# A change to a kernel

A Trainium2 kernel in Tile for eight cores. Each change is traced through the code before it is run; then its result is given, and at the end why.

## The inputs

From the reference program:

~~~python
D_MODEL = 1024
BATCH = 1
SEQ = 256
DEPTH = 1
GRID_W = 64
CTX_LEN = 256
W_CONV = 1024
CONV_K = 31
W_LRU = 1024
LRU_HEADS = 8
LRU_HEAD_DIM = W_LRU // LRU_HEADS
LRU_CONV_K = 4
LRU_C = 8.0
N_GROUPS = 4
EXPERTS_PER_GROUP = 4
N_EXPERTS = N_GROUPS * EXPERTS_PER_GROUP
TOP_K_IN_GROUP = 2
D_EXPERT = 512
EPS = 1e-6
SPLITS = (W_CONV, 2 * W_CONV, 2 * W_CONV + W_LRU, 2 * W_CONV + 2 * W_LRU, 2 * W_CONV + 2 * W_LRU + D_MODEL)
REC0 = 2 * W_CONV + W_LRU
REC1 = 2 * W_CONV + 2 * W_LRU
IN_COLS = 2 * W_CONV + 2 * W_LRU + 2 * D_MODEL
kernel_name = "hybrid_conformer_rglru_hmoe_prefix_block"
~~~

The reference program's inputs, by name, type and shape, before any split over the cores:

~~~text
x: bfloat16 [1, 256, 1024]
c: bfloat16 [1, 1024]
ctx: bfloat16 [1, 256, 1024]
c_ctx: bfloat16 [1024]
w_ada: bfloat16 [1, 1024, 6144]
b_ada: bfloat16 [1, 6144]
g_mix: bfloat16 [1, 1024]
w_in: bfloat16 [1, 1024, 6144]
b_in: bfloat16 [1, 6144]
conv_w: bfloat16 [1, 31, 1024]
conv_b: bfloat16 [1, 1024]
ln_g: bfloat16 [1, 1024]
ln_b: bfloat16 [1, 1024]
w_pa: bfloat16 [1, 1024, 1024]
lru_conv_w: bfloat16 [1, 4, 1024]
lru_conv_b: bfloat16 [1, 1024]
w_r_f: bfloat16 [1, 8, 128, 128]
b_r_f: bfloat16 [1, 8, 128]
w_i_f: bfloat16 [1, 8, 128, 128]
b_i_f: bfloat16 [1, 8, 128]
lam_f: bfloat16 [1, 1024]
w_r_b: bfloat16 [1, 8, 128, 128]
b_r_b: bfloat16 [1, 8, 128]
w_i_b: bfloat16 [1, 8, 128, 128]
b_i_b: bfloat16 [1, 8, 128]
lam_b: bfloat16 [1, 1024]
w_pb: bfloat16 [1, 1024, 1024]
w_o: bfloat16 [1, 1024, 1024]
g_ffn: bfloat16 [1, 1024]
w_grp: bfloat16 [1, 1024, 4]
b_grp: bfloat16 [1, 4]
w_er: bfloat16 [1, 1024, 16]
b_er: bfloat16 [1, 16]
w_gate: bfloat16 [1, 16, 1024, 512]
w_up: bfloat16 [1, 16, 1024, 512]
w_down: bfloat16 [1, 16, 512, 1024]
g_final: bfloat16 [1024]
~~~

## The kernel

This version passes the check below.

~~~python
from concourse import mybir
import concourse.bass as bass
DT = mybir.dt
F32, F16, BF16 = DT.float32, DT.float16, DT.bfloat16
ACT = mybir.ActivationFunctionType
OP = mybir.AluOpType
AX = mybir.AxisListType
ALL = ("core_a", "core_b", "hbm")
G8 = [list(range(8))]
C = 96
EPS = 1e-6
def input_shard_spec():
    own = {
        "conv_w": (None, None, ALL),
        "conv_b": (None, ALL),
        "ln_g": (None, ALL),
        "ln_b": (None, ALL),
        "w_pa": (None, None, ALL),
        "lru_conv_w": (None, None, ALL),
        "lru_conv_b": (None, ALL),
        "lam_f": (None, ALL),
        "lam_b": (None, ALL),
        "w_pb": (None, None, ALL),
        "w_o": (None, None, ALL),
        "w_grp": (None, ALL, None),
        "w_er": (None, ALL, None),
        "w_gate": (None, ALL, None, None),
        "w_up": (None, ALL, None, None),
        "w_down": (None, ALL, None, None),
    }
    for s in ("r", "i"):
        for d in ("f", "b"):
            own[f"w_{s}_{d}"] = (None, ALL, None, None)
            own[f"b_{s}_{d}"] = (None, ALL, None)
    return own
def kernel(tc, ins, outs):
    with tc.sbuf_pool(name="sb", bufs=1) as sb, tc.psum_pool(name="ps", bufs=8) as pp:
        with tc.manual_schedule():
            build(tc, ins, outs[0], sb, pp)
def build(tc, ins, out, sb, pp):
    nc = tc.nc
    V, S, T, PL = nc.vector, nc.scalar, nc.tensor, nc.gpsimd
    def t(shape, dt, name, tag=None):
        return sb.tile(shape, dt, name=name, tag=tag or name)
    def bank(name, shape=(128, 512), dt=F32):
        return pp.tile(list(shape), dt, name=name, tag="bank")
    def load(dst, src, after=None, q=nc.sync):
        d = q.dma_start(out=dst, in_=src)
        if after is not None:
            tc.add_manual_dep(d.ins, after.ins.name, mybir.DependencyInfo(mybir.DependencyClass.Sync, mybir.DependencyReason.DATA), reason="keeps the queues free for the exchange")
        return d
    cc_sb = t([128, 2, 8], BF16, "cc_sb")
    pr1 = t([56, 128], BF16, "pr1")
    prA = t([42, 128], BF16, "prA")
    prB = t([2, 128], BF16, "prB")
    prC = t([4, 128], BF16, "prC")
    xin = t([128, 4, 1024], BF16, "xin")
    dact = t([128, 4], F32, "dact")
    eps_t = t([128, 1], F32, "eps_t")
    wm = t([128, 512], F16, "wm")
    V.memset(eps_t[:], EPS)
    V.memset(wm[:], 0.0)
    load(cc_sb[:, 0, :], ins["c"][0].rearrange("(p k) -> p k", k=8))
    load(cc_sb[:, 1, :], ins["c_ctx"][:].rearrange("(p k) -> p k", k=8), q=S)
    S.activation(dact[:, 0:1], eps_t[:], ACT.Tanh)
    def load_x(b, q=nc.sync):
        load(xin[:, b, :], (ins["ctx"] if b < 2 else ins["x"])[0, (b % 2) * 128:(b % 2) * 128 + 128, :], q=q)
    load_x(0, S)
    pid = nc.partition_id()
    wada = ins["w_ada"][0].rearrange("(p k) c -> p k c", k=8)
    wa1 = t([128, 8, 256], BF16, "wa1")
    load(wa1[:], wada[:, :, bass.ds(pid * 256, 256)])
    load(prB[0:1, :], ins["lam_f"][:], q=S)
    load(prB[1:2, :], ins["lam_b"][:], q=S)
    load(pr1[0:48, :], ins["b_ada"][0].rearrange("(r c) -> r c", c=128), q=S)
    load_x(1, S)
    load_x(2)
    load_x(3)
    win = ins["w_in"][0].rearrange("(k p) c -> p k c", p=128)
    w_in = [t([128, 8, 128], BF16, f"win{j}") for j in range(6)]
    wa2 = t([128, 8, 512], BF16, "wa2")
    pr3 = t([19, 128], BF16, "pr3")
    xo = t([128, 2, 128], BF16, "xo")
    wr16 = t([128, 20], BF16, "wr16")
    br = t([1, 20], BF16, "br")
    wg_lru = t([128, 4, 128], BF16, "wg_lru")
    wp = {n: t([128, 8, 128], BF16, n) for n in ("w_pb", "w_pa", "w_o")}
    wgt = [t([128, 8, 512], BF16, f"w_gate{e}") for e in range(2)]
    wup = [t([128, 8, 512], BF16, f"w_up{e}") for e in range(2)]
    wdn = [t([128, 4, 1024], BF16, f"wdn{e}") for e in range(2)]
    def load_win(j, after=None):
        load(w_in[j][:], win[:, :, bass.ds(pid * 128 + j * 1024, 128)], after)
    def load_expert(n, e, after=None):
        w = {"w_gate": wgt, "w_up": wup, "w_down": wdn}[n][e]
        load(w[:], ins[n][0, e].rearrange("(k p) f -> p k f", p=128), after)
    a1r = t([128, 8, 4], F32, "a1r")
    a2r = t([128, 8, 4], F32, "a2r")
    lbr = t([128, 8, 20], F32, "lbr")
    st2r = t([128, 8, 4], F32, "st2r")
    y_all = t([128, 8, 256], F16, "y_all")
    s_all = t([128, 8, 256], F16, "s_all")
    m_all = t([128, 8, 256], F16, "m_all")
    st5r = t([128, 8, 42], F32, "st5r")
    xs_all = t([128, 8, 256], F16, "xs_all")
    xres = t([128, 8, 32], F32, "xres")
    r6 = t([128, 8, 256], F16, "r6")
    r6b = t([128, 8, 256], F16, "r6b")
    jr = t([128, 8, 4], F32, "jr")
    o_q = [t([128, 8, 256], BF16, f"o{q}") for q in range(4)]
    dsts = [a1r, a2r, lbr, st2r, y_all, s_all, m_all, st5r, xs_all, xres, r6, r6b, jr, *o_q]
    with tc.collective(replica_groups=G8, shared_outs=[d[:] for d in dsts], sems=len(dsts)) as cc:
        sem = {id(d): s for d, s in zip(dsts, cc.sems)}
        def gather(dst, src, a2a=False, rows=(0, 128)):
            kw = dict(rearrange="R p S f -> S p R f") if a2a else dict(repeat="R p f -> S p R f")
            d = dst[rows[0]:rows[1]]
            inc = cc.remote_dma_broadcast_einops(d, src, remote_sem=sem[id(dst)], **kw)
            cc.wait_inc(sem[id(dst)], inc, acquire=[d])
        ones32 = t([128, 128], F32, "ones32")
        V.memset(ones32[:], 1.0)
        id32 = t([128, 128], F32, "id32")
        PL.memset(id32[:], 0.0)
        PL.affine_select(out=id32[:], in_=id32[:], compare_op=OP.not_equal, fill=1.0, base=0, pattern=[[-1, 128]], channel_multiplier=1)
        load(pr1[48:56, :], ins["g_mix"][0].rearrange("(r c) -> r c", c=128), q=PL)
        load(prA[0:31, :], ins["conv_w"][0], q=PL)
        load(prA[31:35, :], ins["lru_conv_w"][0], q=PL)
        load(prA[36:42, :], ins["b_in"][0].rearrange("(j c) -> j c", j=6)[:, bass.ds(pid * 128, 128)], q=PL)
        load(prA[35:36, :], ins["lru_conv_b"][:], q=PL)
        for i, n in enumerate(("b_r_f", "b_i_f", "b_r_b", "b_i_b")):
            load(prC[i:i + 1, :], ins[n][0], q=PL)
        id16 = t([128, 128], F16, "id16")
        V.tensor_copy(id16[:], id32[:])
        idb = t([128, 128], BF16, "idb")
        V.tensor_copy(idb[:], id32[:])
        ones16 = t([128, 128], F16, "ones16")
        V.memset(ones16[:], 1.0)
        inv16 = t([128, 1], F16, "inv16")
        V.memset(inv16[:], 1.0 / 1024)
        quarter = t([128, 1], F32, "quarter")
        V.memset(quarter[:], 0.25)
        xrp = t([128, 2, 259], F16, "xrp")
        V.memset(xrp[:, :, 0:2], 0.0)
        V.memset(xrp[:, :, 258:259], 0.0)
        zp = t([128, 4, 94], F16, "zp")
        V.memset(zp[:, :, 0:15], 0.0)
        V.memset(zp[:, :, 79:94], 0.0)
        wbank = bank("wbank")
        def warm(n):
            for _ in range(n):
                T.matmul(wbank[:], wm[:, 0:128], wm[:], start=True, stop=True)
        cf = t([128, 2, 8], F32, "cf")
        V.tensor_scalar(cf[:], cc_sb[:], scalar1=0.5, scalar2=None, op0=OP.mult)
        cth = t([128, 2, 8], F32, "cth")
        S.activation(cth[:], cf[:], ACT.Tanh)
        sc16 = t([128, 8, 2], F16, "sc16")
        V.scalar_tensor_tensor(sc16[:].rearrange("p k v -> p v k"), cth[:], 1.0, cf[:], op0=OP.add, op1=OP.mult)
        ss = t([128, 5], F32, "ss")
        rs = t([128, 4], F32, "rs")
        rl = t([128, 4], F32, "rl")
        dr = t([128, 4, 128], F16, "dr")
        junk = t([128, 2, 1024], F16, "junk")
        def sq_act(b, lo, hi, col):
            S.activation(junk[:, 0, lo:hi], xin[:, b, lo:hi], ACT.Square, accum_out=ss[:, col:col + 1])
        def sq_dve(b, lo, hi, col):
            V.scalar_tensor_tensor(junk[:, 1, lo:hi], xin[:, b, lo:hi], 1.0, xin[:, b, lo:hi], op0=OP.mult, op1=OP.mult, accum_out=ss[:, col:col + 1])
        ptp = bank("ptp", (128, 1024), BF16)
        warm(4)
        T.transpose(ptp[:, 0:2], prB[:], idb[0:2, 0:2])
        warm(6)
        ptB = t([128, 2], F32, "ptB")
        V.tensor_copy(ptB[:], ptp[:, 0:2])
        sq_dve(1, 0, 1024, 1)
        sq_act(0, 0, 1024, 0)
        lab = t([128, 2], F32, "lab")
        S.activation(lab[:], ptB[:], ACT.Abs)
        lex = t([128, 2], F32, "lex")
        S.activation(lex[:], lab[:], ACT.Exp, scale=-1.0)
        S.activation(dact[:, 1:2], lex[:, 0:1], ACT.Sqrt)
        pa1 = bank("pa1")
        for b in range(2):
            for k in range(8):
                T.matmul(pa1[:, 2 * b:2 * b + 2], wa1[:, k, b * 128:b * 128 + 128], sc16[:, k, :], start=(k == 0), stop=(k == 7))
        a1s = t([128, 4], F32, "a1s")
        e1 = V.tensor_copy(a1s[:], pa1[:, 0:4])
        gather(a1r, a1s[:])
        for j in (3, 1, 0):
            load_win(j, e1)
        for i, n in enumerate(("w_r_f", "w_i_f", "w_r_b", "w_i_b")):
            load(wg_lru[:, i, :], ins[n][0, 0])
        load_win(2)
        load(pr3[0:8, :], ins["g_ffn"][0].rearrange("(r c) -> r c", c=128))
        load(pr3[8:16, :], ins["g_final"][:].rearrange("(r c) -> r c", c=128))
        load(pr3[16:17, :], ins["conv_b"][:])
        load(pr3[17:18, :], ins["ln_g"][:])
        load(pr3[18:19, :], ins["ln_b"][:])
        load_win(4)
        load_win(5)
        for n in ("w_pb", "w_pa", "w_o"):
            load(wp[n][:], ins[n][0].rearrange("(k p) c -> p k c", p=128))
        load(xo[:], ins["x"][0].rearrange("(b p) d -> p b d", p=128)[:, :, bass.ds(pid * 128, 128)])
        load(wr16[:, 0:4], ins["w_grp"][0])
        load(wr16[:, 4:20], ins["w_er"][0])
        load(br[:, 0:4], ins["b_grp"][:])
        load(br[:, 4:20], ins["b_er"][:])
        T.transpose(ptp[:, 128:184], pr1[:], idb[0:56, 0:56])
        pt1 = t([128, 56], F32, "pt1")
        V.tensor_copy(pt1[:], ptp[:, 128:184])
        S.activation(rl[:, 0:2], ss[:, 0:2], ACT.Sqrt, bias=eps_t[:], scale=1.0 / 1024)
        V.reciprocal(rs[:, 0:2], rl[:, 0:2])
        for b in range(2):
            V.tensor_scalar(dr[:, b, :], id16[:], scalar1=rs[:, b:b + 1], scalar2=None, op0=OP.mult)
        sq_act(2, 0, 1024, 2)
        sq_dve(3, 0, 512, 3)
        sq_act(3, 512, 1024, 4)
        V.tensor_add(ss[:, 3:4], ss[:, 3:4], ss[:, 4:5])
        S.activation(rl[:, 2:4], ss[:, 2:4], ACT.Sqrt, bias=eps_t[:], scale=1.0 / 1024)
        V.reciprocal(rs[:, 2:4], rl[:, 2:4])
        a1 = t([128, 16, 2], F32, "a1")
        V.tensor_add(a1[:], a1r[:].rearrange("p r (b v) -> p (r b) v", v=2), pt1[:, 0:16].unsqueeze(2).broadcast_to([128, 16, 2]))
        g1 = t([128, 8, 2], F32, "g1")
        V.scalar_tensor_tensor(g1[:], a1[:, 8:16, :], 1.0, pt1[:, 48:56].unsqueeze(2).broadcast_to([128, 8, 2]), op0=OP.add, op1=OP.mult)
        for b in (2, 3):
            V.tensor_scalar(dr[:, b, :], id16[:], scalar1=rs[:, b:b + 1], scalar2=None, op0=OP.mult)
        warm(2)
        hx = t([128, 8, 512], F16, "hx")
        for q in range(2):
            v = 1 - q
            lo = 256 * q
            for kk in range(4):
                tp = bank(f"tp{q}{kk}", (128, 2, 256))
                for k2 in range(2):
                    k = kk * 2 + k2
                    for b in range(2):
                        T.matmul(tp[:, k2, b * 128:b * 128 + 128], xin[:, 2 * q + b, k * 128:k * 128 + 128], dr[:, 2 * q + b, :], start=True, stop=True)
                for k in (kk * 2, kk * 2 + 1):
                    if kk % 2 == 0:
                        S.activation(hx[:, k, lo:lo + 256], tp[:, k % 2, :], ACT.Identity, bias=a1[:, k, v:v + 1], scale=g1[:, k, v:v + 1])
                    else:
                        V.tensor_scalar(hx[:, k, lo:lo + 256], tp[:, k % 2, :], scalar1=g1[:, k, v:v + 1], scalar2=a1[:, k, v:v + 1], op0=OP.mult, op1=OP.add)
            if q == 0:
                pts = bank("pts", (128, 1024), BF16)
                T.transpose(pts[:, 0:42], prA[:], idb[0:42, 0:42])
                T.transpose(pts[:, 128:132], prC[:], idb[0:4, 0:4])
                ptA = t([128, 42], F32, "ptA")
                V.tensor_copy(ptA[:], pts[:, 0:42])
                ptAh = t([128, 42], F32, "ptAh")
                V.tensor_scalar(ptAh[:], ptA[:], scalar1=0.5, scalar2=None, op0=OP.mult)
        def pcol(i, half=False):
            return (ptAh if half else ptA)[:, i:i + 1]
        dg = t([128, 35, 128], BF16, "dg")
        for lo_, hi_ in ((31, 35), (0, 8), (8, 16), (16, 24), (24, 31)):
            PL.tensor_tensor(out=dg[:, lo_:hi_, :], in0=idb[:].unsqueeze(1).broadcast_to([128, hi_ - lo_, 128]), in1=ptA[:, lo_:hi_].unsqueeze(2).broadcast_to([128, hi_ - lo_, 128]), op=OP.mult)
        lln = t([128, 2], F32, "lln")
        S.activation(lln[:], lex[:], ACT.Ln, bias=ones32[:, 0:1])
        S.activation(dact[:, 2:3], lln[:, 0:1], ACT.Tanh)
        def proj(j, lo, n, ps):
            for k in range(8):
                T.matmul(ps, w_in[j][:, k, :], hx[:, k, lo:lo + n], start=(k == 0), stop=(k == 7))
        pxr, pxc = [bank("pxr0"), bank("pxr1")], []
        xc = t([128, 512], F16, "xc")
        pv = bank("pv")
        thv = t([128, 256], F32, "thv")
        for h in range(2):
            proj(3, 256 * h, 256, pxr[h][:, 0:256])
            V.tensor_scalar(xrp[:, h, 2:258], pxr[h][:, 0:256], scalar1=pcol(39), scalar2=None, op0=OP.add)
        proj(1, 256, 256, pv[:, 0:256])
        S.activation(thv[:], pv[:, 0:256], ACT.Tanh, bias=pcol(37, True), scale=0.5)
        for h in range(2):
            pxc.append(bank(f"pxc{h}"))
            for i in range(4):
                T.matmul(pxc[h][:, 0:256], dg[:, 31 + i, :], xrp[:, h, i:i + 256], start=(i == 0), stop=(i == 3))
            V.tensor_scalar(xc[:, 256 * h:256 * h + 256], pxc[h][:, 0:256], scalar1=pcol(35), scalar2=None, op0=OP.add)
        ptCh = t([128, 4], F32, "ptCh")
        V.tensor_scalar(ptCh[:], pts[:, 128:132], scalar1=0.5, scalar2=None, op0=OP.mult)
        lmx = t([128, 2], F32, "lmx")
        V.tensor_scalar(lmx[:], ptB[:], scalar1=-1.0, scalar2=0.0, op0=OP.mult, op1=OP.max)
        sp = t([128, 2], F32, "sp")
        V.tensor_add(sp[:], lmx[:], lln[:])
        m4 = t([128, 2], F32, "m4")
        V.tensor_scalar(m4[:], sp[:], scalar1=-4.0, scalar2=None, op0=OP.mult)
        pu = bank("pu")
        proj(0, 256, 256, pu[:, 0:256])
        th, a_, bx, e2, sq = {}, {}, {}, {}, {}
        def gate(i):
            pg = bank(f"pg{i}")
            T.matmul(pg[:], wg_lru[:, i, :], xc[:], start=True, stop=True)
            th[i] = t([128, 512], F32, f"th{i}")
            S.activation(th[i][:], pg[:], ACT.Tanh, bias=ptCh[:, i:i + 1], scale=0.5)
        def a_of(d):
            a_[d] = t([128, 512], F32, f"a{d}")
            S.activation(a_[d][:], th[2 * d][:], ACT.Exp, bias=m4[:, d:d + 1], scale=m4[:, d:d + 1])
        def e2_of(d):
            e2[d] = t([128, 512], F32, f"e2{d}")
            PL.tensor_mul(e2[d][:], a_[d][:], a_[d][:])
        def bx_of(d):
            bx[d] = t([128, 512], F32, f"bx{d}")
            V.scalar_tensor_tensor(bx[d][:], th[2 * d + 1][:], 1.0, xc[:], op0=OP.add, op1=OP.mult)
        uh = t([128, 256], F32, "uh")
        V.tensor_scalar(uh[:], pu[:, 0:256], scalar1=0.5, scalar2=pcol(36, True), op0=OP.mult, op1=OP.add)
        V.scalar_tensor_tensor(zp[:, :, 15:79], thv[:].rearrange("p (r n) -> p r n", r=4), 1.0, uh[:].rearrange("p (r n) -> p r n", r=4), op0=OP.add, op1=OP.mult)
        gate(0)
        a_of(0)
        e2_of(0)
        gate(1)
        py = bank("py")
        yg = t([128, 256], F32, "yg")
        y2 = t([128, 256], F32, "y2")
        y3 = t([128, 256], F32, "y3")
        gate(2)
        a_of(1)
        e2_of(1)
        gate(3)
        proj(2, 256, 256, py[:, 0:256])
        pp3 = bank("pp3", (128, 1024), BF16)
        T.transpose(pp3[:, 0:19], pr3[:], idb[0:19, 0:19])
        V.tensor_scalar(yg[:], py[:, 0:256], scalar1=pcol(38), scalar2=None, op0=OP.add)
        V.tensor_mul(y2[:], yg[:], yg[:])
        V.scalar_tensor_tensor(y3[:], y2[:], 1.0 / 0.044715, yg[:], op0=OP.add, op1=OP.mult)
        bx_of(0)
        thy = t([128, 256], F32, "thy")
        S.activation(thy[:], y3[:], ACT.Tanh, scale=0.7978845608028654 * 0.044715)
        S.activation(dact[:, 3:4], thy[:, 0:1], ACT.Sqrt, bias=eps_t[:], scale=0.0)
        bx_of(1)
        pt3 = t([128, 19], F32, "pt3")
        V.tensor_copy(pt3[:], pp3[:, 0:19])
        pt3h = t([128, 3], F32, "pt3h")
        V.tensor_scalar(pt3h[:], pt3[:, 16:19], scalar1=0.5, scalar2=None, op0=OP.mult)
        dlg = t([128, 128], F16, "dlg")
        V.tensor_scalar(dlg[:], id16[:], scalar1=pt3h[:, 1:2], scalar2=None, op0=OP.mult)
        gy = t([128, 256], F32, "gy")
        V.scalar_tensor_tensor(gy[:], thy[:], 1.0, yg[:], op0=OP.add, op1=OP.mult)
        pz = bank("pz")
        for i in range(31):
            T.matmul(pz[:, 0:256].rearrange("p (r n) -> p r n", r=4), dg[:, i, :], zp[:, :, i:i + 64], start=(i == 0), stop=(i == 30))
        zc = t([128, 256], F16, "zc")
        V.tensor_scalar(zc[:], pz[:, 0:256], scalar1=pt3[:, 16:17], scalar2=None, op0=OP.add)
        zq = t([128, 256], BF16, "zq")
        V.tensor_mul(zq[:], zc[:], zc[:])
        for d in range(2):
            sq[d] = e2[d]
            S.activation(sq[d][:], e2[d][:], ACT.Sqrt, bias=quarter[:], scale=-0.25)
        pst = bank("pst")
        for b in range(2):
            T.matmul(pst[:, b:b + 1], zc[:, b * 128:b * 128 + 128], inv16[:], start=True, stop=True)
        for b in range(2):
            T.matmul(pst[:, 2 + b:3 + b], zq[:, b * 128:b * 128 + 128], inv16[:], start=True, stop=True)
        h0, h1 = th[0], th[2]
        V.tensor_mul(bx[0][:], bx[0][:], sq[0][:])
        st2 = t([128, 4], F32, "st2")
        e2i = V.tensor_copy(st2[:], pst[:, 0:4])
        gather(st2r, st2[:])
        load(wa2[:], wada[:, :, bass.ds(pid * 512 + 2048, 512)], e2i)
        pgr = bank("pgr")
        T.matmul(pgr[:, 0:128], ones16[:], dlg[:], start=True, stop=True)
        grow = t([128, 128], F16, "grow")
        S.activation(grow[:], pgr[:, 0:128], ACT.Identity)
        warm(2)
        pgab = bank("pgab")
        proj(4, 256, 256, pgab[:, 0:256])
        proj(5, 256, 256, pgab[:, 256:512])
        V.tensor_mul(bx[1][:], bx[1][:], sq[1][:])
        V.tensor_tensor_scan(h0[:], a_[0][:], bx[0][:], 0.0, op0=OP.mult, op1=OP.add)
        mom = t([128, 4], F32, "mom")
        V.tensor_reduce(mom[:], st2r[:].rearrange("p r c -> p c r"), axis=AX.X, op=OP.add)
        msq = t([128, 2], F32, "msq")
        V.tensor_mul(msq[:], mom[:, 0:2], mom[:, 0:2])
        var = t([128, 2], F32, "var")
        V.tensor_sub(var[:], mom[:, 2:4], msq[:])
        V.tensor_scalar(var[:], var[:], scalar1=0.0, scalar2=None, op0=OP.max)
        V.tensor_tensor_scan(h1[:, 0:256][:, ::-1], a_[1][:, 0:256][:, ::-1], bx[1][:, 0:256][:, ::-1], 0.0, op0=OP.mult, op1=OP.add)
        sd = t([128, 2], F32, "sd")
        S.activation(sd[:], var[:], ACT.Sqrt, bias=eps_t[:])
        S.activation(dact[:, 3:4], sd[:, 0:1], ACT.Tanh)
        tha = t([128, 256], F32, "tha")
        thb = t([128, 256], F32, "thb")
        S.activation(thb[:], pgab[:, 256:512], ACT.Tanh, bias=pcol(41, True), scale=0.5)
        S.activation(tha[:], pgab[:, 0:256], ACT.Tanh, bias=pcol(40, True), scale=0.5)
        ab = t([128, 4], F32, "ab")
        V.reciprocal(ab[:, 0:2], sd[:])
        V.scalar_tensor_tensor(ab[:, 2:4], mom[:, 0:2], -1.0, ab[:, 0:2], op0=OP.mult, op1=OP.mult)
        dab = t([128, 4, 128], F16, "dab")
        for i in range(4):
            V.tensor_scalar(dab[:, i, :], id16[:], scalar1=ab[:, i:i + 1], scalar2=None, op0=OP.mult)
        V.tensor_tensor_scan(h1[:, 256:512][:, ::-1], a_[1][:, 256:512][:, ::-1], bx[1][:, 256:512][:, ::-1], h1[:, 0:1], op0=OP.mult, op1=OP.add)
        hs = t([128, 256], F32, "hs", tag="thy")
        V.tensor_add(hs[:], h0[:, 256:512], h1[:, 256:512])
        yb = t([128, 256], F16, "yb")
        V.scalar_tensor_tensor(yb[:], hs[:], 0.5, gy[:], op0=OP.mult, op1=OP.mult)
        gather(y_all, yb[:])
        pab = bank("pab")
        T.matmul(pab[:], grow[:], dab[:].rearrange("p i n -> p (i n)"), start=True, stop=True)
        pa2 = bank("pa2")
        for b in range(4):
            for k in range(8):
                T.matmul(pa2[:, 2 * b:2 * b + 2], wa2[:, k, b * 128:b * 128 + 128], sc16[:, k, :], start=(k == 0), stop=(k == 7))
        warm(3)
        zl = t([128, 256], F32, "zl", tag="thv")
        V.tensor_mul(zl[:], zc[:], pab[:, 0:256])
        zh = t([128, 256], F32, "zh", tag="yg")
        V.scalar_tensor_tensor(zh[:], pab[:, 256:512], pt3h[:, 2:3], zl[:], op0=OP.add, op1=OP.add)
        zt = t([128, 256], F32, "zt")
        S.activation(zt[:], zh[:], ACT.Tanh)
        s16 = t([128, 256], F16, "s16")
        e3 = V.scalar_tensor_tensor(s16[:], zt[:], 1.0, zh[:], op0=OP.add, op1=OP.mult)
        gather(s_all, s16[:])
        a2s = t([128, 4], F32, "a2s")
        V.tensor_copy(a2s[:], pa2[:, 0:8].rearrange("p (b v) -> p b v", v=2)[:, :, 0])
        gather(a2r, a2s[:])
        load_expert("w_gate", 0, e3)
        S.activation(dact[:, 0:1], zt[:, 0:1], ACT.Sqrt, bias=eps_t[:], scale=0.0)
        pxo = bank("pxo", (128, 1024), BF16)
        for b in range(2):
            T.transpose(pxo[:, b * 128:b * 128 + 128], xo[:, b, :], idb[:])
        xt = t([128, 256], F32, "xt", tag="uh")
        V.tensor_copy(xt[:], pxo[:, 0:256])
        wr32 = t([128, 20], F32, "wr32")
        V.tensor_copy(wr32[:], wr16[:])
        br32 = t([1, 20], F32, "br32")
        V.tensor_scalar(br32[:], br[:], scalar1=0.125, scalar2=None, op0=OP.mult)
        pm = bank("pm")
        pmb = bank("pmb")
        for k in range(8):
            T.matmul(pmb[:, 0:256], wp["w_pb"][:, k, :], y_all[:, k, :], start=(k == 0), stop=(k == 7))
        warm(1)
        for k in range(8):
            T.matmul(pm[:, 0:256], wp["w_pa"][:, k, :], s_all[:, k, :], start=(k == 0), stop=(k == 7))
        a2 = t([128, 32], F32, "a2")
        V.tensor_add(a2[:], a2r[:].rearrange("p r b -> p (r b)"), pt1[:, 16:48])
        ow = t([128, 3], F32, "ow")
        V.tensor_copy(ow[:, 2:3], a2[:, bass.ds(pid + 8, 1)])
        shb = t([128, 128], F32, "shb")
        V.tensor_scalar(shb[:], ones32[:], scalar1=ow[:, 2:3], scalar2=None, op0=OP.mult)
        g2 = t([128, 8], F32, "g2")
        V.scalar_tensor_tensor(g2[:], a2[:, 16:24], 1.0, pt3[:, 0:8], op0=OP.add, op1=OP.mult)
        V.tensor_scalar(ow[:, 0:1], a2[:, bass.ds(pid, 1)], scalar1=0.5, scalar2=None, op0=OP.mult)
        V.tensor_copy(ow[:, 1:2], g2[:, bass.ds(pid, 1)])
        mb = t([128, 256], F32, "mb", tag="y3")
        V.scalar_tensor_tensor(mb[:], thb[:], 1.0, pmb[:, 0:256], op0=OP.add, op1=OP.mult)
        ma = t([128, 256], F32, "ma", tag="y2")
        V.scalar_tensor_tensor(ma[:], tha[:], 1.0, pm[:, 0:256], op0=OP.add, op1=OP.mult)
        m16 = t([128, 256], F16, "m16")
        e4 = V.tensor_add(m16[:], ma[:], mb[:])
        gather(m_all, m16[:])
        load_expert("w_up", 0, e4)
        plb = bank("plb")
        T.matmul(plb[:, 0:20], shb[:], wr32[:], start=True, stop=False)
        T.matmul(plb[:, 0:20], ones32[0:1, :], br32[:], start=False, stop=True)
        lbs = t([128, 20], F32, "lbs")
        V.tensor_copy(lbs[:], plb[:, 0:20])
        gather(lbr, lbs[:])
        gfd = t([128, 8, 128], BF16, "gfd", tag="win4")
        for k in range(8):
            V.tensor_scalar(gfd[:, k, :], idb[:], scalar1=pt3[:, 8 + k:9 + k], scalar2=None, op0=OP.mult)
        tri = t([128, 128], F16, "tri")
        PL.affine_select(out=tri[:], in_=ones16[:], compare_op=OP.is_gt, fill=0.0, base=0, pattern=[[1, 128]], channel_multiplier=-1)
        iot = t([128, 3 * C], F16, "iot")
        PL.iota(iot[:], pattern=[[1, 3 * C]], base=1, channel_multiplier=0, allow_small_or_imprecise_dtypes=True)
        warm(6)
        po = bank("po")
        for k in range(8):
            T.matmul(po[:, 0:256], wp["w_o"][:, k, :], m_all[:, k, :], start=(k == 0), stop=(k == 7))
        x2 = t([128, 256], F32, "x2", tag="gy")
        V.scalar_tensor_tensor(x2[:], po[:, 0:256], ow[:, 0:1], xt[:], op0=OP.mult, op1=OP.add)
        xs16 = t([128, 256], F16, "xs16")
        V.tensor_scalar(xs16[:], x2[:], scalar1=ow[:, 1:2], scalar2=None, op0=OP.mult)
        xq = t([128, 256], BF16, "xq")
        S.activation(xq[:], x2[:], ACT.Square)
        xl16 = t([128, 256], F16, "xl16")
        V.scalar_tensor_tensor(xl16[:], x2[:], ow[:, 1:2], xs16[:], op0=OP.mult, op1=OP.subtract)
        prt = bank("prt")
        pxs = bank("pxs", (128, 256), F16)
        for b in range(2):
            T.transpose(pxs[:, b * 128:b * 128 + 128], xs16[:, b * 128:b * 128 + 128], id16[:])
        for b in range(2):
            T.matmul(prt[:, 21 * b + 20:21 * b + 21], xq[:, b * 128:b * 128 + 128], ones16[:, 0:1], start=True, stop=True)
        for b in range(2):
            T.matmul(prt[:, 21 * b:21 * b + 20], xs16[:, b * 128:b * 128 + 128], wr16[:], start=True, stop=False)
            T.matmul(prt[:, 21 * b:21 * b + 20], xl16[:, b * 128:b * 128 + 128], wr16[:], start=False, stop=True)
        xsn = t([128, 256], F16, "xsn")
        S.activation(xsn[:], pxs[:], ACT.Identity)
        st5 = t([128, 42], F32, "st5")
        e5 = V.tensor_copy(st5[:], prt[:, 0:42])
        gather(st5r, st5[:])
        gather(xs_all, xsn[:])
        gather(xres, x2[:].rearrange("p (s n) -> p s n", s=8), a2a=True)
        load_expert("w_gate", 1, e5)
        load_expert("w_up", 1)
        load_expert("w_down", 0)
        load_expert("w_down", 1)
        lb = t([128, 20], F32, "lb")
        V.tensor_reduce(lb[:], lbr[:].rearrange("p r c -> p c r"), axis=AX.X, op=OP.add)
        lg = t([128, 2, 21], F32, "lg")
        lgr = st5r[:].rearrange("p r (b c) -> p b c r", b=2)
        V.tensor_reduce(lg[:, :, 20:21], lgr[:, :, 20:21, :], axis=AX.X, op=OP.add)
        r2l = t([128, 2], F32, "r2l")
        S.activation(r2l[:], lg[:, :, 20], ACT.Sqrt, bias=eps_t[:], scale=1.0 / 1024)
        S.activation(dact[:, 1:2], r2l[:, 0:1], ACT.Exp)
        for b in range(2):
            V.tensor_reduce(lg[:, b, 0:20], lgr[:, b, 0:20, :], axis=AX.X, op=OP.add)
        r2 = t([128, 2], F32, "r2")
        V.reciprocal(r2[:], r2l[:])
        lo = t([128, 2, 20], F32, "lo")
        for b in range(2):
            V.scalar_tensor_tensor(lo[:, b, :], lg[:, b, 0:20], r2[:, b:b + 1], lb[:], op0=OP.mult, op1=OP.add)
        gm = t([128, 2], F32, "gm")
        V.tensor_reduce(gm[:], lo[:, :, 0:4], axis=AX.X, op=OP.max)
        lgrp = lo[:, :, bass.ds(pid // 2 * 4 + 4, 4)]
        lown = lo[:, :, bass.ds(pid * 2 + 4, 2)]
        ahead = t([128, 2, 2, 4], F32, "ahead")
        for e in range(2):
            V.tensor_tensor(ahead[:, :, e, :], lgrp, lown[:, :, e:e + 1].broadcast_to([128, 2, 4]), op=OP.is_gt)
        isg = t([128, 2, 1], F32, "isg")
        V.tensor_tensor(isg[:], lo[:, :, bass.ds(pid // 2, 1)], gm[:].unsqueeze(2), op=OP.is_ge)
        cnt_ = t([128, 2, 2], F32, "cnt_")
        V.tensor_reduce(cnt_[:], ahead[:], axis=AX.X, op=OP.add)
        mo = t([128, 2, 2], F16, "mo")
        V.scalar_tensor_tensor(mo[:], cnt_[:], 1.5, isg[:].broadcast_to([128, 2, 2]), op0=OP.is_lt, op1=OP.mult)
        gd = t([128, 2, 4], F32, "gd")
        V.tensor_sub(gd[:], lo[:, :, 0:4], gm[:].unsqueeze(2).broadcast_to([128, 2, 4]))
        ge = t([128, 2, 4], F32, "ge")
        S.activation(ge[:], gd[:], ACT.Exp)
        S.activation(dact[:, 0:1], ge[:, 0, 0:1], ACT.Silu)
        warm(9)
        ppos = bank("ppos")
        T.matmul(ppos[:, 0:2], tri[:], mo[:, 0, :], start=True, stop=True)
        T.matmul(ppos[:, 2:4], tri[:], mo[:, 1, :], start=True, stop=False)
        T.matmul(ppos[:, 2:4], ones16[:], mo[:, 0, :], start=False, stop=True)
        warm(2)
        posm = t([128, 2, 2], F32, "posm")
        V.scalar_tensor_tensor(posm[:], ppos[:, 0:4].rearrange("p (b e) -> p b e", b=2), 1.0, mo[:], op0=OP.add, op1=OP.mult)
        def gather_mat(p):
            pm_ = t([128, 2, 2 * C], F16, f"P{p}", tag="P")
            for b in range(2):
                for e in range(2):
                    V.tensor_scalar(pm_[:, b, e * C:e * C + C], iot[:, p * C:p * C + C], scalar1=posm[:, b, e:e + 1], scalar2=r2[:, b:b + 1], op0=OP.is_equal, op1=OP.mult)
            return pm_
        P0 = gather_mat(0)
        pen = t([128, 2, 4], F32, "pen")
        V.tensor_scalar(pen[:], gd[:], scalar1=0.0, scalar2=-3e38, op0=OP.is_lt, op1=OP.mult)
        em = t([128, 2, 16], F32, "em")
        V.tensor_add(em[:].rearrange("p b (g e) -> p b g e", g=4), lo[:, :, 4:20].rearrange("p b (g e) -> p b g e", g=4), pen[:].unsqueeze(3).broadcast_to([128, 2, 4, 4]))
        top = t([128, 2, 8], F32, "top")
        for b in range(2):
            V.max(top[:, b, :], em[:, b, :])
        emo = em[:, :, bass.ds(pid * 2, 2)]
        d12 = t([128, 2], F32, "d12")
        V.tensor_sub(d12[:], top[:, :, 1], top[:, :, 0])
        def weights():
            th12 = t([128, 2], F32, "th12")
            S.activation(th12[:], d12[:], ACT.Tanh, scale=0.5)
            gs = t([128, 2], F32, "gs")
            V.tensor_reduce(gs[:], ge[:], axis=AX.X, op=OP.add)
            hg = t([128, 2], F32, "hg")
            V.reciprocal(hg[:], gs[:])
            V.tensor_scalar(hg[:], hg[:], scalar1=0.5, scalar2=None, op0=OP.mult)
            dw = t([128, 2], F32, "dw")
            V.scalar_tensor_tensor(dw[:], th12[:], -2.0, hg[:], op0=OP.mult, op1=OP.mult)
            w2 = t([128, 2], F32, "w2")
            V.scalar_tensor_tensor(w2[:], th12[:], 1.0, hg[:], op0=OP.add, op1=OP.mult)
            is1 = t([128, 2, 2], F32, "is1")
            V.tensor_tensor(is1[:], emo, top[:, :, 0:1].broadcast_to([128, 2, 2]), op=OP.is_ge)
            cb = t([128, 2, 2], F32, "cb")
            V.tensor_mul(cb[:], is1[:], dw[:].unsqueeze(2).broadcast_to([128, 2, 2]))
            V.tensor_add(cb[:], cb[:], w2[:].unsqueeze(2).broadcast_to([128, 2, 2]))
            return cb
        st = {}
        def moe_front(p, pm_):
            hm = t([128, 8, 2 * C], F16, f"hm{p}", tag="hx")
            for kk in range(4):
                ph = bank(f"ph{p}_{kk}", (128, 2, 256))
                for k2 in range(2):
                    k = 2 * kk + k2
                    for b in range(2):
                        T.matmul(ph[:, k2, 0:2 * C], xs_all[:, k, b * 128:b * 128 + 128], pm_[:, b, :], start=(b == 0), stop=(b == 1))
                for k in (2 * kk, 2 * kk + 1):
                    if kk % 2 == 0:
                        V.tensor_scalar(hm[:, k, :], ph[:, k % 2, 0:2 * C], scalar1=a2[:, 8 + k:9 + k], scalar2=None, op0=OP.add)
                    else:
                        S.activation(hm[:, k, :], ph[:, k % 2, 0:2 * C], ACT.Identity, bias=a2[:, 8 + k:9 + k])
            return hm
        def scatter_mat(p):
            pc_ = t([128, 2, 2, C], F16, f"Pc{p}", tag="Pc")
            for b in range(2):
                for e in range(2):
                    V.tensor_scalar(pc_[:, b, e, :], iot[:, p * C:p * C + C], scalar1=posm[:, b, e:e + 1], scalar2=st["cb"][:, b, e:e + 1], op0=OP.is_equal, op1=OP.mult)
            return pc_
        def moe_back(p, hm, pc_, write):
            pgu, ac = {}, []
            for e in range(2):
                for w, nm in ((wgt, "g"), (wup, "u")):
                    ps = bank(f"p{nm}{p}{e}", (128, 4, 128))
                    pgu[nm, e] = ps
                    for f in range(4):
                        for k in range(8):
                            T.matmul(ps[:, f, 0:C], w[e][:, k, f * 128:f * 128 + 128], hm[:, k, e * C:e * C + C], start=(k == 0), stop=(k == 7))
                sg = t([128, 4, C], F32, f"sg{p}{e}", tag=("win0", "win2")[e])
                S.activation(sg[:], pgu["g", e][:, :, 0:C], ACT.Silu)
                a = t([128, 4, C], F16, f"ac{p}{e}", tag=f"ac{e}")
                V.tensor_mul(a[:], sg[:], pgu["u", e][:, :, 0:C])
                ac.append(a)
            y16 = []
            for e in range(2):
                yy = t([C, 1024], F16, f"yy{p}{e}", tag=("win3", "win1")[e])
                for h_ in range(2):
                    pd = bank(f"pd{p}{e}{h_}")
                    for f in range(4):
                        T.matmul(pd[0:C, :], ac[e][:, f, :], wdn[e][:, f, h_ * 512:h_ * 512 + 512], start=(f == 0), stop=(f == 3))
                    if h_ == 0:
                        V.tensor_copy(yy[:, 0:512], pd[0:C, :])
                    else:
                        S.activation(yy[:, 512:1024], pd[0:C, :], ACT.Identity)
                y16.append(yy)
                if e == 0:
                    pS = bank(f"pS{p}", (128, 2, 256), F16)
                    for e_ in range(2):
                        for b in range(2):
                            T.transpose(pS[0:C, e_, b * 128:b * 128 + 128], pc_[:, b, e_, :], id16[:])
                    Sm = t([C, 2, 256], F16, f"Sm{p}", tag="Sm")
                    V.tensor_copy(Sm[:], pS[0:C])
            for kk in range(4):
                pq = bank(f"pq{p}_{kk}", (128, 2, 256))
                for k2 in range(2):
                    k = 2 * kk + k2
                    for e in range(2):
                        T.matmul(pq[:, k2, :], y16[e][:, k * 128:k * 128 + 128], Sm[:, e, :], start=(e == 0), stop=(e == 1))
                for k2 in range(2):
                    write(2 * kk + k2, pq[:, k2, :])
        hm0 = moe_front(0, P0)
        mask = t([128, 2, 16], F16, "mask")
        V.tensor_tensor(mask[:], em[:], top[:, :, 1:2].broadcast_to([128, 2, 16]), op=OP.is_ge)
        st["cb"] = weights()
        pc0 = scatter_mat(0)
        acc = t([128, 8, 8, 32], F16, "acc", tag="junk")
        def write0(k, ps):
            if k % 4 < 2:
                V.tensor_scalar(acc[:, :, k, :], ps.rearrange("p (s n) -> p s n", s=8), scalar1=a2[:, 24 + k:25 + k], scalar2=None, op0=OP.mult)
            else:
                S.activation(acc[:, :, k, :], ps.rearrange("p (s n) -> p s n", s=8), ACT.Identity, scale=a2[:, 24 + k:25 + k])
        pcn = bank("pcn")
        T.matmul(pcn[0:1, 0:16], ones16[:, 0:1], mask[:, 0, :], start=True, stop=False)
        T.matmul(pcn[0:1, 0:16], ones16[:, 0:1], mask[:, 1, :], start=False, stop=True)
        cnt = t([1, 1], F32, "cnt")
        V.tensor_reduce(cnt[:], pcn[0:1, 0:16], axis=AX.X, op=OP.max)
        cnti = t([1, 1], mybir.dt.int32, "cnti")
        V.tensor_copy(cnti[:], cnt[:])
        moe_back(0, hm0, pc0, write0)
        warm(6)
        gather(r6, acc[:].rearrange("p s k n -> p s (k n)"), a2a=True)
        most = nc.values_load(cnti[0:1, 0:1], min_val=0, max_val=256)
        with tc.If(most > C):
            accx = t([128, 8, 256], F32, "accx", tag="xin")
            accb = t([128, 8, 8, 32], F16, "accb", tag="wa1")
            def write1(k, ps):
                V.tensor_scalar(accx[:, k, :], ps, scalar1=a2[:, 24 + k:25 + k], scalar2=None, op0=OP.mult)
            def write2(k, ps):
                V.scalar_tensor_tensor(accb[:, :, k, :], ps.rearrange("p (s n) -> p s n", s=8), a2[:, 24 + k:25 + k], accx[:, k, :].rearrange("p (s n) -> p s n", s=8), op0=OP.mult, op1=OP.add)
            for p, wr in ((1, write1), (2, write2)):
                moe_back(p, moe_front(p, gather_mat(p)), scatter_mat(p), wr)
            gather(r6b, accb[:].rearrange("p s k n -> p s (k n)"), a2a=True)
            pfx = bank("pfx")
            for r in range(8):
                T.matmul(pfx[:, 0:256], id16[:], r6b[:, r, :], start=(r == 0), stop=(r == 7))
            V.tensor_add(xres[:].rearrange("p k n -> p (k n)"), pfx[:, 0:256], xres[:].rearrange("p k n -> p (k n)"))
        gather(jr, a1s[:])
        S.activation(dact[:, 2:3], eps_t[:], ACT.Sqrt)
        pf = bank("pf")
        for r in range(8):
            T.matmul(pf[:, 0:256], id16[:], r6[:, r, :], start=(r == 0), stop=(r == 7))
        xf16 = t([128, 8, 32], F16, "xf16")
        V.tensor_add(xf16[:].rearrange("p k n -> p (k n)"), pf[:, 0:256], xres[:].rearrange("p k n -> p (k n)"))
        xfq = t([128, 8, 32], F32, "xfq")
        V.scalar_tensor_tensor(xfq[:].rearrange("p k n -> p (k n)"), xf16[:].rearrange("p k n -> p (k n)"), 1.0 / 1024, xf16[:].rearrange("p k n -> p (k n)"), op0=OP.mult, op1=OP.mult)
        xfk = t([128, 32], BF16, "xfk")
        with nc.allow_low_precision(reason="the sum runs in float32, only its result is rounded"):
            V.tensor_reduce(xfk[:], xfq[:].rearrange("p k n -> p n k"), axis=AX.X, op=OP.add)
        pss = bank("pss")
        for q in range(4):
            T.matmul(pss[32 * q:32 * q + 32, 0:1], xfk[:], ones16[:, 0:1], start=True, stop=True)
        pyo = bank("pyo")
        for k in range(8):
            q = k // 2
            T.matmul(pyo[32 * q:32 * q + 32, (k % 2) * 128:(k % 2) * 128 + 128], xf16[:, k, :], gfd[:, k, :], start=True, stop=True)
        rfl = t([128, 1], F32, "rfl")
        S.activation(rfl[:], pss[:, 0:1], ACT.Sqrt, bias=eps_t[:])
        rf = t([128, 1], F32, "rf")
        V.reciprocal(rf[:], rfl[:])
        of = t([128, 256], BF16, "of")
        V.tensor_scalar(of[:], pyo[:, 0:256], scalar1=rf[:], scalar2=None, op0=OP.mult)
        for q in range(4):
            gather(o_q[q], of[32 * q:32 * q + 32, :], rows=(32 * q, 32 * q + 32))
    od = out[0].rearrange("(r t) (q c) -> q t r c", t=32, q=4)
    for q in range(4):
        eng = nc.sync if q % 2 == 0 else nc.scalar
        eng.dma_start(out=od[q], in_=o_q[q][32 * q:32 * q + 32])
~~~

## The check

Each version is built for the chip and then run in the instruction-level simulator with its race detector on. The run must end, and the outputs must be finite and agree with the reference within bounds. A version can fail by a data race, a semaphore race, a deadlock, NaN or inf, wrong values, a read of memory that it has not written, or a refusal by the build. The simulator fills memory that was never written with NaN and refuses most reads of bytes that still belong to an earlier tile. Tile gives a tile its slot at its first write; tiles of one tag take their slots in the order in which the code first writes them, while other ready work may be reordered; a deadlock over slots is found when the kernel is built.

## Change 1, to the kernel above

~~~diff
--- before.py
+++ after.py
@@ -205,9 +205,10 @@
         pt1 = t([128, 56], F32, "pt1")
         V.tensor_copy(pt1[:], ptp[:, 128:184])
         S.activation(rl[:, 0:2], ss[:, 0:2], ACT.Sqrt, bias=eps_t[:], scale=1.0 / 1024)
-        V.reciprocal(rs[:, 0:2], rl[:, 0:2])
+        PL.tensor_scalar(rs[:, 0:2], ss[:, 0:2], scalar1=1.0 / 1024, scalar2=-0.5, op0=OP.mult, op1=OP.pow)
         for b in range(2):
             V.tensor_scalar(dr[:, b, :], id16[:], scalar1=rs[:, b:b + 1], scalar2=None, op0=OP.mult)
+        big=t([128,512],F32,'big',tag='th1'); PL.tensor_scalar(big[:], junk[:,0,0:512], scalar1=1.0, scalar2=0.5, op0=OP.max, op1=OP.pow)
         sq_act(2, 0, 1024, 2)
         sq_dve(3, 0, 512, 3)
         sq_act(3, 512, 1024, 4)
~~~

### Trace

1. The diff has one hunk with two edits.
 - `V.reciprocal(rs[:, 0:2], rl[:, 0:2])` becomes `PL.tensor_scalar(rs[:, 0:2], ss[:, 0:2], 1/1024, -0.5, mult, pow)`. It reads `ss` columns 0 and 1 and writes `rs` columns 0 and 1.
 - A new tile `big`, [128, 512] F32 with tag `th1`, is written by a GpSimd `max` then `pow` from `junk[:,0,0:512]`.
 - No PSUM bank and no explicit semaphore is named.

2. Who writes `ss[:, 0:2]` before the new read? `sq_dve(1, 0, 1024, 1)` gives column 1 on VectorE and `sq_act(0, 0, 1024, 0)` gives column 0 on ScalarE, both as `accum_out` and both earlier in the code. They are producers on other engines, and Tile derives the waits from tile accesses. The later `sq_act(2...)`, `sq_dve(3...)` and `sq_act(3...)` write columns 2, 3 and 4, so they do not overlap the read. This closes on the two `accum_out` lines.

3. Is the value right? The old path was `rl = sqrt(ss/1024 + eps)` and `rs = 1/rl`. The new one is `(ss/1024)^-0.5`. For a mean square near 1 the missing 1e-6 moves the result by about 5e-7 relative, far below the F16 rounding of `dr`. Only an all-zero row of `ctx` would give inf. Blocks 0 and 1 are `ctx` rows, and nothing printed makes them zero; the inputs are drawn. The kept `S.activation(rl[:, 0:2], ...)` now feeds nothing, which harms nothing; `rl[:, 2:4]` is still written and read for the other blocks.

4. Does the consumer still wait? `dr[:, b, :]` for b = 0, 1 on VectorE reads `rs[:, b:b+1]`, now written by GpSimd. That is a tracked cross-engine dependency. `V.reciprocal(rs[:, 2:4], ...)` writes other columns later. No removed line carried a manual wait.

5. Are the new operands legal for GpSimd? `rs`, `ss`, `junk` and `big` all come from the SBUF pool, so the PSUM ban in the Trainium skill's PSUM page is not touched. Output and input have equal shapes, [128, 2] and [128, 512], starting at partition 0. F16 in and F32 out are ordinary element sizes, and the scalars are immediates. Whether `pow` is accepted in a GpSimd tensor_scalar is something the Trainium skill does not say. No printed line shows a refusal, so this remains a residual doubt rather than a finding.

6. What does `junk[:, 0, 0:512]` hold when `big` reads it? `sq_act(0, 0, 1024, 0)` wrote columns 0 to 1023 of row 0, so all 512 are written. `sq_act(2, 0, 1024, 2)` comes next and rewrites them, so ScalarE must wait for GpSimd; the code order makes that a tracked WAR. `sq_dve` uses `junk[:, 1, ...]`, which is disjoint. The values are squares, at least 0; `max` with 1 and the power 0.5 stay finite.

7. Can tag `th1` deadlock? With `bufs=1` the slot's first writer is `big`, and the second is `th[1]` in `gate(1)`, also [128, 512] F32. Slot size stays 2048 bytes per partition, so space does not grow. `big` has one accessor, its own write, so its release follows that write. `gate(1)`'s ScalarE Tanh waits on it. `big` needs only `sq_act(0)`, which precedes `gate(1)` on ScalarE. No cycle arises. Reads of `th[1]` go through the later tile, so no stale name is read.

8. What about the GpSimd neighbours? Earlier are `id32`, `affine_select` and small loads; later is the `dg` loop, which needs `ptA`. `ptA` needs the loads of `prA`, a transpose and a VectorE copy. VectorE now stalls at `dr` until GpSimd finishes `rs`, and what the `rs` instruction reads comes only from earlier VectorE and ScalarE work. If `gather(a1r, ...)` waits on this queue, its send needs `a1s`, written before the hunk on every core, so the cores cannot wait in a ring. The two new instructions share no written bytes, so the Q7 cross-core staleness named in the GPSIMD page does not arise.

9. Is the dead tile refused? `dact` is also written and never read by any engine, so a tile nobody reads is not in itself unusual here, and Tile has a release for `big` from its sole accessor.

10. Weighing: no race, cycle or value fault follows from the lines. The riskiest new access is the GpSimd read of `junk` beside `sq_act(2)`'s rewrite, closed by the tracked WAR. The residual risk is the legality of `pow` on GpSimd. The forecast is a pass, with a build refusal next most likely.

Verdict before the run: it passes the check (chance of passing: 73 in 100).

### Result

The version was refused by the build.

~~~text
AssertionError: tensor_scalar on nc.gpsimd: op0=mult and op1=pow must each be one of bypass, add, subtract, mult, max, min, is_equal, is_gt, is_ge, is_le, is_lt, the Pool engine's TENSOR_SCALAR op set (neuron-cc: NCC_IXCG966 "Instruction engine check failed (Pool)"; a bit-vector op pair is a Vector-engine-only form there, NCC_IBIR766). not_equal and the bit-vector ops run on nc.vector.tensor_scalar; divide, pow, mod and abs_max on neither engine's tensor_scalar
~~~

## Trying a fix

The message refuses a `tensor_scalar` on `nc.gpsimd` with `op0=mult` and `op1=pow`. That pair is the changed `PL.tensor_scalar(rs[:, 0:2], ...)`. Step 5 held `pow` only as a doubt. `mult` is in the printed Pool set and `pow` is not, and the message bars `pow` from VectorE's `tensor_scalar` too, so changing the engine is no cure. The added `big` line pairs `max` with `pow` and has the same slip; the build stopped before it. A repair has to supply the root and the inverse by other instructions. GpSimd can keep the scaling by 1/1024 and the `max`, both in the set. ScalarE's `Sqrt`, used here already, gives both roots, and `V.reciprocal` has to return for `rs`, because no printed Pool operation inverts. Adding `EPS` on GpSimd replaces the old bias.

~~~diff
--- before.py
+++ after.py
@@ -205,9 +205,11 @@
         pt1 = t([128, 56], F32, "pt1")
         V.tensor_copy(pt1[:], ptp[:, 128:184])
-        S.activation(rl[:, 0:2], ss[:, 0:2], ACT.Sqrt, bias=eps_t[:], scale=1.0 / 1024)
-        PL.tensor_scalar(rs[:, 0:2], ss[:, 0:2], scalar1=1.0 / 1024, scalar2=-0.5, op0=OP.mult, op1=OP.pow)
+        PL.tensor_scalar(rs[:, 0:2], ss[:, 0:2], scalar1=1.0 / 1024, scalar2=EPS, op0=OP.mult, op1=OP.add)
+        S.activation(rl[:, 0:2], rs[:, 0:2], ACT.Sqrt)
+        V.reciprocal(rs[:, 0:2], rl[:, 0:2])
         for b in range(2):
             V.tensor_scalar(dr[:, b, :], id16[:], scalar1=rs[:, b:b + 1], scalar2=None, op0=OP.mult)
-        big=t([128,512],F32,'big',tag='th1'); PL.tensor_scalar(big[:], junk[:,0,0:512], scalar1=1.0, scalar2=0.5, op0=OP.max, op1=OP.pow)
+        big=t([128,512],F32,'big',tag='th1'); PL.tensor_scalar(big[:], junk[:,0,0:512], scalar1=1.0, scalar2=None, op0=OP.max)
+        S.activation(big[:], big[:], ACT.Sqrt)
         sq_act(2, 0, 1024, 2)
         sq_dve(3, 0, 512, 3)
~~~

Both Pool instructions now use only listed operations, so this refusal should go. The chain through `rs` and `rl` runs GpSimd, ScalarE, VectorE, with each read and rewrite tracked, and its value is the original one. `big` gains an in-place ScalarE `Sqrt` that precedes `gate(1)` on the same engine, so tag `th1` is released without a cycle and no space is added. A second refusal hidden by the first, over the F16 input for example, is the main risk and looks small. Chance of passing: 90 in 100.

The patched version passed the check.

The run confirms that both lines are legal without `pow`; it was not run on a chip. The patch cures the fault. It gives up the one-step GpSimd power: ScalarE takes the roots and `V.reciprocal` returns. "`V.reciprocal` has to return" goes too far, since the message lists only the `tensor_scalar` set. "its value is the original one" holds up to rounding, as scale and `EPS` now come in a separate instruction.

## Why change 1 failed

The rule that decides the case is in the message alone: a `tensor_scalar` on GpSimd takes its ALU ops from a fixed set, and both op slots are held to it. Shapes, dtypes and memory play no part. Before the change, the kernel had no `tensor_scalar` on GpSimd and no power: the inverse root was split into an `ACT.Sqrt` activation on ScalarE and a `V.reciprocal` on VectorE.

On a chip. The build refuses this version, so no program exists and nothing reaches a chip.

The trace in hindsight. Step 5 went wrong. It did ask the right question, "Whether `pow` is accepted in a GpSimd tensor_scalar", but set it down as "a residual doubt rather than a finding" after checking only the memory, the shapes, the start partition, the element sizes and the kind of scalar. Step 10 then named the same point as the residual risk, with a build refusal next most likely, yet forecast a pass. That no printed line showed a refusal was taken as leave to proceed.

The printed code gave a hint, not a proof. Every `tensor_scalar` in the kernel before the change is on `V`, none uses `pow`, and every inverse root there is an `ACT.Sqrt` followed by `V.reciprocal`. The GpSimd compute calls are `memset`, `affine_select`, `iota`, `tensor_tensor` and `tensor_mul`. Thus the engine, instruction and op were a new combination, used twice.

Step 3's 5e-7 relative change is right for a mean square near 1. Steps 6 and 7, on `junk` and tag `th1`, describe a program that was never built. The patched version keeps the read of `junk` and the tag, with a second access to `big`, and it passed.

To carry over. When a change moves arithmetic to GpSimd, check each ALU op against the set that the engine accepts for that instruction form, apart from memory and dtype: per this message, `pow` is outside `tensor_scalar` on both GpSimd and VectorE.
